# A change to a kernel

A Trainium2 kernel in Tile. Each change is traced through the code before it is run; then its result is given, and at the end why.

## The inputs

From the reference program:

~~~python
D_MODEL = 1024
BATCH = 1
SEQ = 512
DEPTH = 1
NSA_HEADS = 8
NSA_KV_GROUPS = 2
NSA_HEAD_DIM = 64
NSA_WIDTH = NSA_HEADS * NSA_HEAD_DIM
NSA_KV_WIDTH = NSA_KV_GROUPS * NSA_HEAD_DIM
CMP_LEN = 32
CMP_STRIDE = 16
CMP_HIDDEN = 256
SEL_BLOCK = 64
SEL_TOPN = 16
WINDOW = 512
Q_BLOCK = 128
ROPE_THETA = 500000.0
ROPE_DIM = NSA_HEAD_DIM // 4
RET_HEADS = 4
RET_QK_DIM = 128
RET_V_DIM = 256
RET_QK_WIDTH = RET_HEADS * RET_QK_DIM
RET_V_WIDTH = RET_HEADS * RET_V_DIM
RET_CHUNK = 128
RET_ROPE_BASE = 10000.0
RMS_EPS = 1e-6
GN_EPS = 1e-6
PROJ_SIZES = (
    NSA_WIDTH,
    NSA_KV_WIDTH,
    NSA_KV_WIDTH,
    NSA_KV_WIDTH,
    NSA_KV_WIDTH,
    NSA_KV_WIDTH,
    NSA_KV_WIDTH,
    NSA_HEADS * 3,
    NSA_WIDTH,
    RET_QK_WIDTH,
    RET_QK_WIDTH,
    RET_V_WIDTH,
    RET_V_WIDTH,
    D_MODEL,
    D_MODEL,
)
PROJ_TOTAL = sum(PROJ_SIZES)
D_MIX = 2 * D_MODEL
ATTN_WIDTH = D_MIX // 2
SB_HEAD_DIM = 64
SB_HEADS = ATTN_WIDTH // SB_HEAD_DIM
SB_BLOCK = 128
def setup_inputs(seed=0):
    out = dict(first_inputs(seed))
    for name, value in second_inputs(seed + 1).items():
        if name != "x":
            out[name + "_2"] = value
    return out
def setup_inputs(seed=0):
    import zlib
    import numpy as np
    out = dict(_drawn_inputs(seed))
    spreads = {}
    factors = {'b_nsa_gate': 7.661,
     'cmp_pe_k': 8.0,
     'cmp_pe_v': 8.0,
     'ffn1_pre_g_2': 5.284,
     'ffn1_post_g_2': 7.416,
     'mix_pre_g_2': 3.578,
     'conv_b_2': 4.508,
     'd_skip_2': 24.848,
     'ssd_norm_g_2': 6.818,
     'attn_norm_g_2': 7.096,
     'mix_post_g_2': 4.838,
     'xa_pre_g_2': 5.901,
     'mem_g_2': 3.881,
     'xa_post_g_2': 23.727,
     'ffn2_pre_g_2': 105.152,
     'ffn2_post_g_2': 198.532}
    for name, (base, spread) in spreads.items():
        noise = np.random.default_rng([zlib.crc32(name.encode()), seed]).standard_normal(out[name].shape)
        drawn = base * np.exp(spread * noise) if base else spread * noise
        out[name] = __import__('jax').numpy.asarray(drawn.astype(out[name].dtype))
    for name, factor in factors.items():
        out[name] = (out[name] * factor).astype(out[name].dtype)
    return out
~~~

## The kernel

This version passes the check below. Parts that the changes do not touch are left out, as marked.

~~~python
from contextlib import ExitStack
import concourse.bass as bass
import concourse.tile as tile
from concourse import mybir
from concourse._compat import with_exitstack
F32 = mybir.dt.float32
F32R = mybir.dt.float32r
AF = mybir.ActivationFunctionType
ALU = mybir.AluOpType
AX = mybir.AxisListType
PSUM = bass.MemoryType.PSUM
EPS = 1e-6
DELAY = 6500.0
TINY = 1.1754943508222875e-38
S = 512
NT = 4
D = 1024
DFF = 2816
C_ID, C_TRI, C_ALL = 0, 128, 256
B_NCOS, B_NSIN, B_RCOS, B_RSIN, B_DEC = 0, 64, 128, 640, 1152
B_CAUS = 1152 + 4 * 512
B_CMP, B_VALID, B_ALL = B_CAUS + 512, B_CAUS + 640, B_CAUS + 644
C_S = 16 + 4 * 128
@with_exitstack
def block_kernel(ctx, tc, A, out, upto=99):
    nc = tc.nc
    V, ACT, PE, POOL = nc.vector, nc.scalar, nc.tensor, nc.gpsimd
    def pool(name, bufs, space=None, stack=ctx):
        kw = {"space": space} if space is not None else {}
        return stack.enter_context(tc.tile_pool(name=name, bufs=bufs, reuse_waits="tile", **kw))
    constp = pool("const", 1)
    xp = pool("xp", 1)
    wp = pool("wp", 2)
    gp = pool("gp", 2)
    ap_ = pool("act", 1)
    sm = pool("sm", 6)
    hp = pool("hp", 2)
# ... lines 38 to 41 left out
    cst = constp.tile([128, C_ALL], F32, name="cst")
# ... lines 43 to 46 left out
    half = constp.tile([128, 16], F32, name="half")
    V.memset(half, -0.5)
    def bcast(src, n, tile_):
        nc.sync.dma_start(tile_, bass.AP(tensor=src.tensor, offset=src.offset, ap=[[0, 128], [1, n]]))
        return tile_
    def gain(name):
        g = gp.tile([128, D], F32, name="gain")
        src = A[name]
        return bcast(src if len(src.shape) == 1 else src[0], D, g)
    def rpow(v, mul, eps, n=1):
        a = sm.tile([128, 16], F32, name="rp_a", bufs=4)
        V.tensor_scalar(a[:, :n], v, mul, eps, op0=ALU.mult, op1=ALU.add)
        r = sm.tile([128, 16], F32, name="rp_r", bufs=4)
        POOL.tensor_tensor(r[:, :n], a[:, :n], half[:, :n], op=ALU.pow)
        return r[:, :n]
    def split(hi, lo, src, scale=None):
        if scale is None:
            ACT.activation(hi, src, AF.Copy)
            V.tensor_tensor(lo, src, hi.bitcast(F32), op=ALU.subtract)
        else:
            ACT.activation(hi, src, AF.Copy, scale=scale)
            V.scalar_tensor_tensor(lo, src, scale, hi.bitcast(F32), op0=ALU.mult, op1=ALU.subtract)
    def after(ins, *others):
        for o in others:
            tc.add_manual_dep(ins.ins, o.ins.name, mybir.DependencyInfo(mybir.DependencyClass.Sync, mybir.DependencyReason.DATA),
                              reason="one run of float32 products")
    def wraw(src, k0, nk, c0, w, raw=None):
        if raw is None:
            raw = wp.tile([128, 1024], F32, name="raw", bufs=3)
        rv = raw[:, :nk * w].rearrange("p (k c) -> p k c", k=nk)
        nc.sync.dma_start(rv, src[k0 * 128:(k0 + nk) * 128, c0:c0 + w].rearrange("(k p) c -> p k c", p=128))
        return raw, rv
    def wload(src, k0, nk, c0, w, slot=None):
        raw, _ = wraw(src, k0, nk, c0, w)
        n = nk * w
        hi, lo = slot() if slot else (wp.tile([128, 1024], F32R, name="whi"), wp.tile([128, 1024], F32R, name="wlo"))
        split(hi[:, :n], lo[:, :n], raw[:, :n])
        return (hi[:, :n].rearrange("p (k c) -> p k c", k=nk), lo[:, :n].rearrange("p (k c) -> p k c", k=nk))
    clock, pend = [0.0], []
    def tick(n):
        clock[0] += max(107.0, n * 0.42)
        while pend and pend[0][0] <= clock[0]:
            pend.pop(0)[1]()
    def later(delay, f):
        pend.append((clock[0] + delay, f))
    def flush():
        while pend:
            pend.pop(0)[1]()
    turn = {}
    def bank(of=(0, 1, 2, 3)):
        n = turn[of] = turn.get(of, -1) + 1
        return mmp.tile([128, 512], F32, name="mm", tag=f"mm{of[n % len(of)]}")
    def new_act():
        return (ap_.tile([128, NT, 8, 128], F32R, name="a_hi"), ap_.tile([128, NT, 8, 128], F32R, name="a_lo"))
    def act_get(pair, k0=0):
        hi, lo = pair
        def get(k, t0, t1):
            return hi[:, t0:t1, k - k0, :], lo[:, t0:t1, k - k0, :]
        return get
    def proj_T(src, c0, ncols, get, consume, K=8, nt=NT, splits=None, of=(0, 1, 2, 3)):
        first = True
        for cc in range(0, ncols, 256):
# ... lines 109 to 114 left out
            for kc in range(0, K, ks):
                nk = min(ks, K - kc)
                hi, lo = wload(src, kc, nk, c0 + cc, w)
                for si, (t0, t1) in enumerate(spl):
                    for j in range(nj):
                        wj = min(128, w - j * 128)
                        o = banks[j][:wj, t0 * 128:t1 * 128]
                        for k in range(nk):
                            xh, xl = get(kc + k, t0, t1)
                            wh, wl = hi[:, k, j * 128:j * 128 + wj], lo[:, k, j * 128:j * 128 + wj]
                            for n, (a, b) in enumerate(((wh, xh), (wh, xl), (wl, xh))):
                                PE.matmul(o, a, b, start=(kc + k == 0 and n == 0 and si == 0),
                                          stop=(kc + k == K - 1 and n == 2), skip_group_check=True)
                                tick((t1 - t0) * 128)
            for j in range(nj):
                consume(cc // 128 + j, banks[j][:min(128, w - j * 128), :nt * 128])
    def lead_T(groups, get, slots, splits=((0, 2), (2, 4))):
        hls = []
        for src, c0, _ in groups:
            hls.append([wload(src, kc, 4, c0, 256, slots.pop(0)) for kc in (0, 4)])
        banks = [[bank() for _ in range(2)] for _ in groups]
        for si, (t0, t1) in enumerate(splits):
            if si:
                flush()
            for g, (_, _, consume) in enumerate(groups):
                for kc in range(2):
                    hi, lo = hls[g][kc]
                    for j in range(2):
                        for k in range(4):
                            xh, xl = get(kc * 4 + k, t0, t1)
                            wh, wl = hi[:, k, j * 128:j * 128 + 128], lo[:, k, j * 128:j * 128 + 128]
                            for n, (a, b) in enumerate(((wh, xh), (wh, xl), (wl, xh))):
                                PE.matmul(banks[g][j][:, t0 * 128:t1 * 128], a, b, start=(kc + k + n + si == 0),
                                          stop=(kc == 1 and k == 3 and n == 2), skip_group_check=True)
                                tick((t1 - t0) * 128)
                if t1 == NT:
                    for j in range(2):
                        consume(j, banks[g][j])
    def proj_X(src, c0, w, get, consume, K=8, nt=NT, tail=1, kp=2, korder=None, between=None, slots=(), ready=None):
        banks = [bank() for _ in range(nt)]
        nch = (K + kp - 1) // kp
        ko = korder or list(range(K))
        def mms(t, ch, hl):
            for k in range(kp):
                kk = ch * kp + k
                if kk >= K:
                    continue
                xh, xl = get(ko[kk], t, t + 1)
                xh, xl = xh[:, 0, :], xl[:, 0, :]
                wh, wl = hl[0][:, k, :], hl[1][:, k, :]
                for n, (a, b) in enumerate(((xh, wh), (xl, wh), (xh, wl))):
                    PE.matmul(banks[t][:, :w], a, b, start=(kk == 0 and n == 0), stop=(kk == K - 1 and n == 2))
                    tick(w)
        for ch in range(nch - tail):
            hl = wload(src, ko[ch * kp], min(kp, K - ch * kp), c0, w)
            for t in range(nt):
                mms(t, ch, hl)
            if between:
                between(ch)
        slots = (None,) * (tail - len(slots)) + tuple(slots)
        last = ready or [(ch, wload(src, ko[ch * kp], min(kp, K - ch * kp), c0, w, slots[ch - nch])) for ch in range(nch - tail, nch)]
        for t in range(nt):
            for ch, hl in last:
                mms(t, ch, hl)
            consume(t, banks[t][:, :w])
        if between:
            between(nch - 1)
    def transpose_split(src, n, dst_pair, t, scale=None, k0=0, of=None):
        for q in range(0, n, 4):
            m = min(4, n - q)
            if of:
                tp = bank(of).rearrange("p (j q) -> p j q", j=4)
            else:
                tp = tpp.tile([128, 4, 128], F32, name="tp") if q else sp.tile([128, 4, 128], F32, name="s")
            for j in range(m):
                PE.transpose(tp[:, j], src[:, (q + j) // 4, (q + j) % 4 * 128:][:, :128], ident)
            split(dst_pair[0][:, t, k0 + q:k0 + q + m], dst_pair[1][:, t, k0 + q:k0 + q + m], tp[:, :m], scale)
    def halved(v):
        return v.rearrange("p (a b) -> p a b", b=512)
    def prenorm_tile(src, g, pair, t, h=None, delay=None):
        while len(pend) > 1:
            pend.pop(0)[1]()
        if h is None:
            h = halved(hp.tile([128, D], F32, name="h"))
        src, g = halved(src), halved(g)
        ss = sm.tile([128, 1], F32, name="ss")
        ACT.activation(h, src, AF.Square, accum_out=ss)
        r = rpow(ss, 1.0 / D, EPS)
        V.scalar_tensor_tensor(h, src, r, g, op0=ALU.mult, op1=ALU.mult)
        if delay is None:
            transpose_split(h, 8, pair, t)
        else:
            later(delay, lambda: transpose_split(h, 8, pair, t))
    def post_pre(src, K, get, g_post, half_scale, g_pre, fg, last=False, dst=None, korder=None, slots=(), tail=1, delay=DELAY):
        gpost = gain(g_post)
        gpre = None if last else gain(g_pre)
        x_sb = xb["x"]
        sss = [None] * NT
        pair = None if last else (dst() if dst else new_act())
        mul, eps = (4.0 / D, 4.0 * EPS) if half_scale else (1.0 / D, EPS)
        def evac(hf):
            def f(t, bank):
                fgt = fg[:, t if hf == 0 else NT + t % 2]
                ss = sm.tile([128, 2], F32, name=f"pss{t}", bufs=1) if hf == 0 else sss[t]
                sss[t] = ss
                ACT.activation(fgt, bank, AF.Square, accum_out=ss[:, hf:hf + 1])
                V.tensor_tensor(fgt, bank, gpost[:, hf * 512:(hf + 1) * 512], op=ALU.mult)
                if hf == 1:
                    s2 = sm.tile([128, 1], F32, name="s2")
                    V.tensor_tensor(s2, ss[:, 0:1], ss[:, 1:2], op=ALU.add)
                    r = rpow(s2, mul, eps)
                    for q in range(2):
                        xs = x_sb[:, t, q * 512:(q + 1) * 512]
                        V.scalar_tensor_tensor(xs, fg[:, t if q == 0 else NT + t % 2], r, xs, op0=ALU.mult, op1=ALU.add)
                        if last:
                            nc.sync.dma_start(out[0].rearrange("(t p) d -> p t d", p=128)[:, t, q * 512:(q + 1) * 512], xs)
                    if not last:
                        prenorm_tile(x_sb[:, t], gpre, pair, t, None, delay)
            return f
        for hf in range(2):
            proj_X(src, hf * 512, 512, get, evac(hf), K=K, korder=korder, tail=max(tail, len(slots)) if hf else 1, slots=slots if hf else ())
        if delay is None:
            flush()
        return pair
    def store_x():
        x_sb = xb["x"]
        for t in range(NT):
            nc.sync.dma_start(out[0].rearrange("(t p) d -> p t d", p=128)[:, t], x_sb[:, t])
    PAIRS = ((0, 0), (0, 1), (1, 0))
    def first_block():
        st = ExitStack()
        cb = pool("cb", 1, stack=st)
        l1 = pool("l1", 1, stack=st)
# ... lines 248 to 250 left out
        x0 = xp.tile([128, NT, D], F32, name="x_in", tag="x")
        w_in = A["w_in"]
        pair = new_act()
        hs = l1.tile([128, NT, D], F32, name="hs", tag="s3")
        spare = l1.tile([128, 4, 1024], F32R, name="wsl", tag="s1")
        kv_w = []
        for t, slot in enumerate((None, None, lambda: (spare[:, 0], spare[:, 1]), lambda: (spare[:, 2], spare[:, 3]))):
            nc.sync.dma_start(x0[:, t], x2d[:, t])
            if t == 0:
                g0 = gain("norm_pre")
                nc.sync.dma_start(cst, A["c_a"])
            prenorm_tile(x0[:, t], g0, pair, t, halved(hs[:, t]))
            kv_w.append((t, wload(w_in, 2 * t, 2, 512, 512, slot)))
        get = act_get(pair)
        cb_t = cb.tile([128, B_ALL], F32, name="cb_t")
        nc.sync.dma_start(cb_t[:, :B_RCOS], A["c_b"][:, :B_RCOS])
        ncos = cb_t[:, B_NCOS:B_NCOS + 64].rearrange("p (t d) -> p t d", t=4)
        nsin = cb_t[:, B_NSIN:B_NSIN + 64].rearrange("p (t d) -> p t d", t=4)
# ... lines 269 to 273 left out
        bg = cb.tile([128, 24], F32, name="bg")
        bcast(A["b_nsa_gate"], 24, bg)
        qS = l1.tile([128, 8, 512], F32R, name="qS", tag="s1")
        kAB = l1.tile([128, 2, 2, 2, 512], F32R, name="kAB", tag="s2")
        kA, kB = kAB[:, 0], kAB[:, 1]
        vv = n1.tile([128, NT, 2, 128], F32, name="vv")
        kvT = n1.tile([128, 4, 256], F32, name="kvT")
        gate = n1.tile([128, NT, 24], F32, name="gate")
        zn = n1.tile([128, 4, 512], F32, name="zn")
        def rope(xv, nh, t):
            c = ncos[:, t:t + 1, :].to_broadcast([128, nh, 16])
            a = l2.tile([128, 8, 16], F32, name="rp1", bufs=1)
            b = l2.tile([128, 8, 16], F32, name="rp2", bufs=1)
            V.tensor_tensor(a[:, :nh], xv[:, :, 0:16], c, op=ALU.mult)
            V.tensor_tensor(b[:, :nh, 0:8], xv[:, :, 8:16], nsin[:, t:t + 1, 0:8].to_broadcast([128, nh, 8]), op=ALU.mult)
            V.tensor_tensor(b[:, :nh, 8:16], xv[:, :, 0:8], nsin[:, t:t + 1, 8:16].to_broadcast([128, nh, 8]), op=ALU.mult)
            V.tensor_tensor(xv[:, :, 0:16], a[:, :nh], b[:, :nh], op=ALU.add)
        def doubled(xv, nh):
            d = l2.tile([128, 8, 2, 64], F32, name="dbl", tag="p")
            V.tensor_copy(d[:, :nh], xv[:, :, None, :].to_broadcast([128, nh, 2, 64]))
            for q in range(0, nh, 4):
                m = min(4, nh - q)
                tp = tpp.tile([128, 4, 128], F32, name="tp")
                for j in range(m):
                    PE.transpose(tp[:, j], d[:, q + j].rearrange("p a b -> p (a b)"), ident)
                yield q, m, tp
        def kpair(br, g, t, src):
            hi, lo = kA[:, br, g, t * 128:(t + 1) * 128], kB[:, br, g, t * 128:(t + 1) * 128]
            split(hi, lo, src)
        def ev_kv(t, bank):
            kv = l2.tile([128, 8, 64], F32, name="kvt", tag="ta")
# ... lines 305 to 316 left out
        def ev_kw(t, bank):
            kv = l2.tile([128, 8, 64], F32, name="kvt", tag="ta")
            ACT.activation(kv[:, 0:2].rearrange("p a b -> p (a b)"), bank[:, 0:128], AF.Copy)
            ACT.activation(vv[:, t, 1], bank[:, 128:256], AF.Copy)
            V.tensor_tensor(gate[:, t], bank[:, 256:280], bg, op=ALU.add)
            rope(kv[:, 0:2], 2, t)
            for q, m, tp in doubled(kv[:, 0:2], 2):
                for g in range(2):
                    kpair(1, g, t, tp[:, g])
        def ev_q(t, bank):
            qt = l2.tile([128, 8, 64], F32, name="qt", tag="ta")
            ACT.activation(qt.rearrange("p a b -> p (a b)"), bank, AF.Copy, scale=-0.125)
            rope(qt, 8, t)
            for q, m, tp in doubled(qt, 8):
                dst = qS[:, q:q + 4, t * 128:(t + 1) * 128]
                ACT.activation(dst, tp, AF.Copy)
                V.tensor_tensor(dst[64:128], tp[64:128], dst[64:128].bitcast(F32), op=ALU.subtract)
        proj_X(w_in, 512, 512, get, ev_kv, tail=4, ready=kv_w)
# ... lines 335 to 341 left out
        kcA = n1.tile([128, 2, 32], F32R, name="kcA")
        kcB = n1.tile([128, 2, 32], F32R, name="kcB")
        vcD = n1.tile([128, 2, 4, 64], F32, name="vcD")
        Rs, w2 = [], []
        for which in range(2):
            nm = "kv"[which]
            pe16 = n1.tile([16, 128], F32, name="pe16")
            nc.sync.dma_start(pe16, A[f"cmp_pe_{nm}"].rearrange("(j p) d -> j (p d)", p=2))
            w2d = n1.tile([128, 2, 2, 64], F32, name=f"w2{nm}")
# ... lines 351 to 353 left out
            tp = tpp.tile([128, 4, 128], F32, name="tp")
            PE.transpose(tp[:, 0, 0:16], pe16, ident[0:16, 0:16])
            pe2 = n1.tile([128, 16], F32, name=f"pe2{nm}")
            V.tensor_copy(pe2, tp[:, 0, 0:16])
            R = l2.tile([128, 16, 2, 32], F32, name=f"R{nm}", tag="pT")
# ... lines 359 to 364 left out
        hid = op_.tile([128, 512], F32, name="ob")[:, 0:256]
        w1t = l1.tile([128, 2, 2, 1024], F32, name="w1t", tag="s3")
        def hidden(ch):
            kc = ch * 4
            w1 = [wraw(A[f"cmp_w1_{nm}"], kc, 4, 0, 256, w1t[:, ch % 2, e])[1] for e, nm in enumerate("kv")]
            for k in range(4):
                for e in range(2):
                    PE.matmul(hid[64 * e:64 * e + 64], Rs[e][:, kc + k], w1[e][:, k], start=(kc + k == 0), stop=(kc + k == 15),
                              skip_group_check=True)
        proj_X(w_in, 0, 512, get, ev_q, between=hidden)
        h0 = l2.tile([128, 256], F32, name="h0", tag="ta")
        h1 = l2.tile([128, 256], F32, name="h1", tag="ta")
# ... lines 377 to 383 left out
        tp = tpp.tile([128, 4, 128], F32, name="tp")
        for k in range(2):
            PE.transpose(tp[:, k], h0[:, k * 128:(k + 1) * 128], ident)
        hT = n1.tile([128, 2, 64], F32, name="hT")
        V.tensor_copy(hT, tp[:, 0:2, 0:64])
        hr = n1.tile([128, 2, 2, 4, 32], F32, name="hr")
        for k in range(2):
            V.tensor_copy(hr[:, k], tp[:, k, 64:128].rearrange("p (a b) -> p a b", a=2)[:, :, None, :].to_broadcast([128, 2, 4, 32]))
        po = op_.tile([128, 512], F32, name="ob")
# ... lines 393 to 402 left out
        ns, held = [0], []
        def sbank():
            ns[0] += 1
            return bank((3,)) if ns[0] % 3 == 0 else sp.tile([128, 512], F32, name="s")
        def attention(qi):
# ... lines 408 to 414 left out
            pc = l2.tile([128, 8, 32], F32, name="pc", bufs=1)
            V.tensor_tensor(pc, s3, cmpm[:, qi:qi + 1].to_broadcast([128, 8, 32]), op=ALU.add)
            mn = l2.tile([128, 8], F32, name="mn")
# ... lines 418 to 420 left out
            c8 = l2.tile([128, 8], F32, name="c8")
# ... lines 422 to 426 left out
            tp = tpp.tile([128, 4, 128], F32, name="tp")
            for g in range(2):
                PE.transpose(tp[:, g], pc[:, g * 4:(g + 1) * 4].rearrange("p a b -> p (a b)"), ident)
            pTc = l2.tile([128, 2, 128], F32, name="pTc", bufs=1)
# ... lines 431 to 433 left out
            ob = op_.tile([128, 512], F32, name="ob").rearrange("p (a q) -> p a q", a=4)
            def compressed(*others):
                for a in range(4):
                    for e in range(2):
                        h = 2 * a + e
                        m = PE.matmul(ob[64 * e:64 * e + 64, a], vcD[:, h // 4, h % 4], pTc[:, h // 4], start=(a == 0), stop=False,
                                      skip_group_check=True)
                        if h == 0:
                            after(m, *others)
            held.append(compressed)
            nk = qi + 1
            W = nk * 128
            def values(br, a, pT):
                def f(*others):
                    g = a // 2
                    for j in range(nk):
                        for e in range(2):
                            m = PE.matmul(ob[64 * e:64 * e + 64, a], vv[:, j, br, g * 64:(g + 1) * 64], pT[:, e, j], start=False,
                                          stop=(br == 1 and j == nk - 1), skip_group_check=True)
                            if j + e == 0:
                                after(m, *others)
                    if br == 1 and a == 3:
                        zq = zn[:, :, qi * 128:(qi + 1) * 128]
                        V.tensor_tensor(zq, zq, ob, op=ALU.mult)
                return f
            for br in range(2):
                for a in range(4):
                    g = a // 2
                    p = l2.tile([128, 2, 512], F32, name="p")
                    pT = l2.tile([128, 2, 4, 128], F32, name="pT")
                    mn = sm.tile([128, 2], F32, name="mn2")
                    c2 = sm.tile([128, 2], F32, name="c2")
# ... lines 466 to 485 left out
                    for e in range(2):
                        if e == 0 or nk > 2:
                            tp = tpp.tile([128, 4, 128], F32, name="tp") if (e if nk > 2 else a % 2) else bank((2,)).rearrange("p (j q) -> p j q", j=4)
# ... lines 489 to 500 left out
        def ev_zn(j, bank):
            ACT.activation(zn[:, j], bank, AF.Tanh, scale=0.5)
            V.scalar_tensor_tensor(zn[:, j], zn[:, j], 1.0, bank, op0=ALU.add, op1=ALU.mult)
        attention(0)
        proj_T(w_in, 1304, 512, get, ev_zn, of=(0, 1))
# ... lines 506 to 508 left out
        qkr = l1.tile([128, 2, 4, 512], F32, name="qkr", tag="s3")
        qrT, krT = qkr[:, 0], qkr[:, 1]
        def ev_rot(dst):
            def f(j, bank):
                sw = l2.tile([128, 512], F32, name="ra", tag="ta")
                ACT.copy(sw[0:64], bank[64:128])
                ACT.copy(sw[64:128], bank[0:64])
                V.tensor_tensor(sw, sw, rsin, op=ALU.mult)
                V.tensor_tensor(dst[:, j], bank, rcos, op=ALU.mult)
                V.tensor_tensor(dst[:, j], dst[:, j], sw, op=ALU.add)
            return f
        proj_T(w_in, 1816, 512, get, ev_rot(qrT), of=(0, 1))
        proj_T(w_in, 2328, 512, get, ev_rot(krT), of=(0, 1))
        oaP = l1.tile([128, 2, NT, 4, 128], F32R, name="oaP", tag="s2")
# ... lines 523 to 528 left out
        zr = l1.tile([128, NT, 1024], F32, name="zr", tag="s1")
        def ev_zr(c):
            def f(t, bank):
                th = l2.tile([128, 512], F32, name="th")
                ACT.activation(th, bank, AF.Tanh, scale=0.5)
                V.scalar_tensor_tensor(zr[:, t, c * 512:(c + 1) * 512], th, 1.0, bank, op0=ALU.add, op1=ALU.mult)
            return f
        for c in range(2):
            proj_X(w_in, 3864 + c * 512, 512, get, ev_zr(c))
        vr = (xp.tile([128, NT, D], F32R, name="vr_hi", tag="x"), n2.tile([128, NT, D], F32R, name="vr_lo", tag="mb"))
        def ev_vr(c):
            def f(t, bank):
                split(*(v[:, t, c * 512:(c + 1) * 512] for v in vr), bank)
            return f
        for c in range(2):
            proj_X(w_in, 2840 + c * 512, 512, get, ev_vr(c))
        AO = [0, 512, 896, 1152]
        def retention(hp2):
            atts = []
            atl = n2.tile([128, 2, 1280], F32R, name="atl", tag="s4")
            for h in (2 * hp2, 2 * hp2 + 1):
                at = (n2.tile([128, 1280], F32R, name=f"att{h % 2}"), atl[:, h % 2])
                for j in range(NT):
                    W = 512 - 128 * j
                    sb = sp.tile([128, 512], F32, name="s")
                    PE.matmul(sb[:, :W], krT[:, h, j * 128:(j + 1) * 128], qrT[:, h, j * 128:], start=True, stop=True)
                    a = l2.tile([128, 512], F32, name="th")
# ... lines 556 to 558 left out
            for i in range(NT):
                ob = op_.tile([128, 512], F32, name="ob") if i % 2 else tpp.tile([128, 4, 128], F32, name="tp").rearrange("p a b -> p (a b)")
# ... lines 561 to 567 left out
                stt = l2.tile([128, 2, 6], F32, name="bst")
                mv = l2.tile([128, 2, 2], F32, name="bmv")
# ... lines 570 to 573 left out
                on = l2.tile([128, 2, 256], F32, name="on", tag="th")
# ... lines 575 to 580 left out
        ma = n2.tile([128, 8, 512], F32, name="ma", tag="s4")
        def ev_tanh(dst):
            def f(j, bank):
                ACT.activation(dst[:, j], bank, AF.Tanh, scale=0.5)
            return f
        mb = n2.tile([128, 8, 512], F32, name="mb")
        proj_T(w_in, 4888, 1024, get, ev_tanh(ma))
        proj_T(w_in, 5912, 1024, get, ev_tanh(mb))
        def ev_a(j, bank):
            V.scalar_tensor_tensor(ma[:, j], ma[:, j], 1.0, bank, op0=ALU.add, op1=ALU.mult)
# ... lines 591 to 594 left out
        mg = (l1.tile([128, NT, 8, 128], F32R, name="mg_hi", tag="s1"), l1.tile([128, NT, 8, 128], F32R, name="mg_lo", tag="s3"))
        def ev_b(j, bank):
            V.scalar_tensor_tensor(mb[:, j], mb[:, j], 1.0, bank, op0=ALU.add, op1=ALU.mult)
            V.tensor_tensor(mb[:, j], mb[:, j], ma[:, j], op=ALU.add)
            v = mb[:, j].rearrange("p (t q) -> p t q", t=NT)
            split(mg[0][:, :, j, :], mg[1][:, :, j, :], v, scale=0.5)
        proj_T(A["w_ret_o"], 0, 1024, act_get(obT), ev_b)
        xb["x"] = xp.tile([128, NT, D], F32, name="x_sb", tag="x")
        nc.sync.dma_start(xb["x"], x2d)
        fg = n2.tile([128, 6, 512], F32, name="fg", tag="s4")
        two = lambda a, b: lambda: (n2.tile([128, 1024], F32R, name="wsl", tag=a), n2.tile([128, 1024], F32R, name="wsl", tag=b))
        wmb = {}
        def of_mb(i):
            def f():
                if not wmb:
                    wmb[0] = n2.tile([128, 4, 1024], F32R, name="wmb", tag="mb")
                return wmb[0][:, 2 * i], wmb[0][:, 2 * i + 1]
            return f
# ... lines 613 to 615 left out
    def ffn(pair, n, nxt, last=False):
        st = ExitStack()
        l1 = pool(f"f{n}a", 1, stack=st)
        l2 = pool(f"f{n}b", 2, stack=st)
        get = act_get(pair)
        w_gu, w_dn = A[f"ffn{n}_w_gu_2"][0], A[f"ffn{n}_w_down_2"][0]
        KF = DFF // 128
        hid = [[l1.tile([128, 2, 512], F32R, name=f"hid_{x}{f}") for x in ("hi", "lo")] for f in range(KF // 2)]
        sg = {}
        def ev_g(f0):
            def f(j, bank):
                s = l2.tile([128, 512], F32, name="sg")
                ACT.activation(s, bank, AF.Silu)
                sg[f0 + j] = s
            return f
        def ev_u(f0):
            def f(j, bank):
                s = sg.pop(f0 + j)
                V.tensor_tensor(s, s, bank, op=ALU.mult)
                split(hid[f0 // 2][0][:, j], hid[f0 // 2][1][:, j], s)
            return f
        def hget(k, t0, t1):
            return [x[:, k % 2, t0 * 128:t1 * 128].rearrange("p (t q) -> p t q", q=128) for x in hid[k // 2]]
        def slot(i):
            return lambda: [l1.tile([128, 1024], F32R, name="wsl", tag=f"hid_{x}{i}") for x in ("hi", "lo")]
# ... lines 641 to 644 left out
        fg = l1.tile([128, 6, 512], F32, name="fg")
# ... lines 646 to 648 left out
    def mixer(pair, st):
        l1 = pool("m1", 1, stack=st)
# ... lines 651 to 653 left out
        get = act_get(pair)
        w = A["w_in_2"][0]
        cw = d1.tile([68, 128], F32, name="cw")
# ... lines 657 to 659 left out
        tp = tpp.tile([128, 4, 128], F32, name="tp")
        PE.transpose(tp[:, 0, 0:68], cw, ident[0:68, 0:68])
        cwT = l1.tile([128, 68], F32, name="cwT")
        V.tensor_copy(cwT, tp[:, 0, 0:68])
        small = d1.tile([128, 3, 16], F32, name="small")
# ... lines 665 to 667 left out
        ones = l1.tile([128, 128], F32, name="ones")
        V.memset(ones, 1.0)
        cs_ = d1.tile([128, C_S], F32, name="cs_")
        nc.sync.dma_start(cs_, A["c_s"])
        own = cs_[0:64, 0:16]
        selR = d1.tile([128, 4, 128], F32R, name="selR")
        ACT.copy(selR, cs_[:, 16:].rearrange("p (c s) -> p c s", c=4))
        xsT = l1.tile([128, 8, 512], F32, name="xsT", tag="u1")
        bcT = d1.tile([128, 4, 512], F32, name="bcT")
        def ev_conv(j, bank):
            acc = d2.tile([128, 512], F32, name="cacc", tag="t2a")
            ACT.activation(acc, bank, AF.Identity, scale=cwT[:, 36 + j:37 + j], bias=cwT[:, 48 + j:49 + j])
            for k in (2, 1, 0):
                sh = 3 - k
                V.scalar_tensor_tensor(acc[:, sh:], bank[:, :512 - sh], cwT[:, k * 12 + j:k * 12 + j + 1], acc[:, sh:],
                                       op0=ALU.mult, op1=ALU.add)
            ACT.activation(xsT[:, j] if j < 8 else bcT[:, j - 8], acc, AF.Silu)
        wu2 = l1.tile([128, 4, 1024], F32R, name="wu2", tag="u2")
# ... lines 686 to 688 left out
        dtr = d1.tile([128, NT, 16], F32, name="dtr")
        w16 = d1.tile([128, 8, 32], F32R, name="w16")
# ... lines 691 to 697 left out
        dts = d2.tile([32, 512], F32, name="dts", tag="t2a")
        V.tensor_copy(dts, bk[:32])
        tp = tpp.tile([128, 4, 128], F32, name="tp")
# ... lines 701 to 704 left out
        def d64(name):
            return d1.tile([128, NT * 16], F32, name=name)
# ... lines 707 to 720 left out
        ea = d1.tile([128, 1, 16], F32, name="ea")
# ... lines 722 to 725 left out
        pa = op_.tile([128, 512], F32, name="ob")
# ... lines 727 to 736 left out
        tp = tpp.tile([128, 4, 128], F32, name="tp")
        PE.transpose(tp[0:64, 0], acs, ident)
        aTh, aTl = d1.tile([64, 1, 128], F32R, name="aTh"), d1.tile([64, 1, 128], F32R, name="aTl")
        split(aTh, aTl, tp[0:64, 0:1])
        rows = d1.tile([128, 16, 128], F32R, name="rows")
# ... lines 742 to 744 left out
        xtok = l1.tile([128, NT, D], F32, name="xtok", tag="u2")
        for c in range(NT):
            for q4 in range(2):
                tp = tpp.tile([128, 4, 128], F32, name="tp")
# ... lines 749 to 751 left out
        def per_head(v64, c, g):
            return v64[:, c * 16 + g * 8:c * 16 + g * 8 + 8][:, :, None].to_broadcast([128, 8, 64])
        gssd = gain("ssd_norm_g_2")
        H = [None, None]
        for c in range(NT):
            sl = slice(c * 128, (c + 1) * 128)
            xdt = d1.tile([128, 2, 8, 64], F32, name="xdt")
            xdec = d1.tile([128, 2, 8, 64], F32, name="xdec")
# ... lines 760 to 764 left out
            tp = tpp.tile([128, 4, 128], F32, name="tp")
# ... lines 766 to 769 left out
            bcb = d2.tile([128, 4, 128], F32, name="bcb")
            ACT.copy(bcb[:, 0:2], tp[:, 0:2])
            V.tensor_tensor(bcb[:, 2:4], tp[:, 2:4], tri[:, None, :].to_broadcast([128, 2, 128]), op=ALU.mult)
            for g in range(2):
                yd = op_.tile([128, 512], F32, name="ob")
                for hq in range(2):
                    h0 = g * 8 + hq * 4
                    sb = sp.tile([128, 512], F32, name="s")
                    s3 = sb.rearrange("p (a b) -> p a b", a=4)
                    PE.matmul(s3, selR[:, c], rows[:, h0:h0 + 4], start=True, stop=True)
                    E = d2.tile([128, 4, 128], F32, name="E", tag="t2a")
# ... lines 781 to 791 left out
                if c > 0:
                    yo = op_.tile([128, 512], F32, name="ob")
                    PE.matmul(yo, bcT[:, 2 + g, sl], H[g].rearrange("p h d -> p (h d)"), start=True, stop=True)
                    tm = d1.tile([128, 512], F32, name="ytm")
                    V.tensor_tensor(tm.rearrange("p (h d) -> p h d", h=8), yo.rearrange("p (h d) -> p h d", h=8), per_head(eacs, c, g), op=ALU.mult)
                    V.tensor_tensor(y, y, tm, op=ALU.add)
                if c < NT - 1:
                    stp = op_.tile([128, 512], F32, name="ob")
                    PE.matmul(stp, bcb[:, g], xdec[:, g].rearrange("p h d -> p (h d)"), start=True, stop=True)
                    Hn = H[g] or d1.tile([128, 8, 64], F32, name=f"H{g}")
# ... lines 802 to 807 left out
        vv = l1.tile([128, NT, D], F32, name="vv", tag="u1")
        vl = l1.tile([32, 128], F32, name="vl")
        V.memset(vl[0:8], 0.0)
        def ev_v(c):
            def f(t, bank):
                ACT.copy(vv[:, t, c * 512:(c + 1) * 512], bank)
            return f
        for c in range(2):
            proj_X(w, 2048 + c * 512, 512, get, ev_v(c))
        vb2 = d1.tile([128, 2, D], F32, name="vb2", tag="bcT")
        vb = [d1.tile([128, D], F32, name="vb0", tag="xdt"), d1.tile([128, D], F32, name="vb1", tag="xdec"), vb2[:, 0], vb2[:, 1]]
# ... lines 819 to 825 left out
        zs = l1.tile([128, NT, D], F32, name="zs", tag="u3")
        def ev_z(g):
            def f(t, bank):
                zsl = zs[:, t, g * 512:(g + 1) * 512]
                ACT.activation(zsl, bank, AF.Tanh, scale=0.5)
                V.scalar_tensor_tensor(zsl, zsl, 1.0, bank, op0=ALU.add, op1=ALU.mult)
                y = xtok[:, t, g * 512:(g + 1) * 512]
                V.tensor_tensor(zsl, zsl, y, op=ALU.mult)
                ss = sm.tile([128, 1], F32, name="ss")
                ACT.activation(y, zsl, AF.Square, accum_out=ss)
                r = rpow(ss, 1.0 / 512, 4.0 * EPS)
                V.scalar_tensor_tensor(zsl, zsl, r, gssd[:, g * 512:(g + 1) * 512], op0=ALU.mult, op1=ALU.mult)
            return f
        def spare():
            t = d1.tile([128, 2, 1024], F32R, name="wsl", tag="rows")
            return t[:, 0], t[:, 1]
# ... lines 842 to 845 left out
        tp = tpp.tile([128, 4, 128], F32, name="tp")
        PE.transpose(tp[:, 0, 0:32], vl, ident[0:32, 0:32])
        vlT = l1.tile([128, NT, 8], F32, name="vlT")
# ... lines 849 to 854 left out
        oaF = l1.tile([128, 8, 512], F32, name="oaF", tag="u2")
        tc.keep_in_program_order(ACT.preload_act_table_set("sigmoid_and_others"))
        own1 = a1.tile([128, 512], F32, name="own1")
        V.memset(own1[:, 0:384], 0.0)
        V.tensor_copy(own1[:, 384:512], tri)
        less1 = a1.tile([128, 1], F32, name="less1")
        V.memset(less1, -1.0)
        sq = a1.tile([128, 512], F32, name="sq")
        GROUPS = (((0, 0), (1, 128)), ((2, 0),), ((3, 0),))
        nb, held = [0], []
        def score_bank(p):
            nb[0] += 1
            return bank((2,)) if p < 7 and nb[0] % 3 == 0 else sp.tile([128, 512], F32, name="s")
        def values(p, segs, aTs, ob):
            def f(*others):
                pv = [(0, 0, 2, 0), (1, 1, 1, 2)] if len(segs) == 2 else [(segs[0][0], j, 1, j) for j in range(segs[0][0] + 1)]
                first = True
                for i, j, n, o in pv:
                    for e in range(2):
                        h = 2 * p + e
                        m = pe(PE.matmul(ob[64 * e:64 * e + 64, i * 128:(i + n) * 128], vv[:, j, h * 64:(h + 1) * 64], aTs[e][:, o:o + n],
                                         start=(i == 0), stop=(n == 2 or j == i), skip_group_check=True))
                        if first:
                            after(m, *others)
                            first = False
                if segs is GROUPS[-1]:
                    for i in range(NT):
                        sl = slice(i * 128, (i + 1) * 128)
                        ACT.activation(oaF[:, p, sl], ob[:, sl], AF.Identity, bias=vlT[:, i, p:p + 1])
                    if p == 0:
                        ACT.activation(sq, oaF[:, p], AF.Square)
                    else:
                        q2 = a1.tile([128, 512], F32, name="q2")
                        ACT.activation(q2, oaF[:, p], AF.Square)
                        V.tensor_tensor(sq, sq, q2, op=ALU.add)
            return f
        pinned = [True]
        def pe(m):
            return tc.keep_in_program_order(m) if pinned[0] else m
        QK = {}
        def projections():
            for p in range(8):
                Q = qk.tile([128, 2, 512], F32R, name="Q")
                K = [qk.tile([128, 2, 512], F32R, name=f"K{i}") for i in range(2)]
                QK[p] = Q, K
                for nm, c0, scale in (("q", 0, 0.125), ("k", 1024, None)):
                    hi = a1.tile([128, 512], F32R, name=f"{nm}h")
                    lo = a1.tile([128, 512], F32R, name=f"{nm}l")
                    wh, wl = wload(w, 0, 8, c0 + p * 128, 128)
                    o = bank((0, 1))
                    for k in range(8):
# ... lines 906 to 908 left out
                        if k == 7:
                            split(hi, lo, o, scale)
                            for r in range(2):
                                for e in range(2):
# ... lines 913 to 915 left out
                                    else:
                                        for i, x in enumerate((hi, lo)):
                                            nc.sync.dma_start(K[i][64 * r:64 * r + 64, e].bitcast(F32), x[rows].bitcast(F32))
                        yield
        stream = projections()
        def steps(n):
            for _ in range(n):
                next(stream, None)
        def score(p, segs, e):
            Q, K = QK[p]
            T = segs[-1][1] + (segs[-1][0] + 1) * 128
            sb = score_bank(p)
            first = True
            for i, off in segs:
                W = (i + 1) * 128
                for n, k in enumerate(K):
                    pe(PE.matmul(sb[:, off:off + W], Q[:, e, i * 128:(i + 1) * 128], k[:, e, :W], start=first, stop=(n == 1),
                                 skip_group_check=True))
                    first = False
            l = a2.tile([128, 512], F32, name="l", bufs=3)
            ACT.activation(l[:, :T], sb[:, :T], AF.Sigmoid, scale=-1.0)
            E = a2.tile([128, 512], F32, name="E", bufs=5)
            for off, W in (((0, 128), (128, 256)) if len(segs) == 2 else ((0, T),)):
                rev = slice(off + W - 1, (off - 1) if off else None, -1)
                last = V.tensor_tensor_scan(E[:, rev], l[:, rev], own1[:, 511:(511 - W) if W < 512 else None:-1], 1.0,
                                            op0=ALU.mult, op1=ALU.max)
            return E, last
        def turned(p, segs, Es, last):
            n = segs[-1][1] // 128 + segs[-1][0] + 1
            own, rest = (slice(0, 3, 2), slice(1, 2)) if len(segs) == 2 else (slice(n - 1, n), slice(0, n - 1))
            aTs = []
            for e in range(2):
                tp = tpp.tile([128, 4, 128], F32, name="tp") if e == 0 or p == 7 else bank((3,)).rearrange("p (j q) -> p j q", j=4)
                for j in range(n):
                    m = pe(PE.transpose(tp[:, j], Es[e][:, j * 128:(j + 1) * 128], ident))
                    if e + j == 0 and not pinned[0]:
                        after(m, last)
                aT = a2.tile([128, 4, 128], F32, name="aT", bufs=4)
                (V.tensor_copy if e else ACT.copy)(aT[:, rest], tp[:, rest])
# ... lines 955 to 959 left out
            if held:
                held.pop()(*(() if pinned[0] else (last,)))
            if segs is GROUPS[0]:
                obs[0] = op_.tile([128, 512], F32, name="ob")
# ... lines 964 to 966 left out
        ORDER = "sss.s..Rs.sR...R.........".replace(" ", "")
# ... lines 968 to 980 left out
        held.pop()()
        osT = new_act()
        for t in range(NT):
            transpose_split(halved(zs[:, t]), 8, osT, t, of=(0, 1))
        sb = sp.tile([128, 512], F32, name="s")
        PE.matmul(sb, ones, sq, start=True, stop=True)
        att.close()
        rstd = l1.tile([128, 3, 512], F32, name="rstd", tag="u3")
# ... lines 989 to 994 left out
        V.scalar_tensor_tensor(r0, r1, 1.5, r0, op0=ALU.add, op1=ALU.mult)
        x1 = pool("mx1", 1, stack=st)
        oaT = (x1.tile([128, NT, 8, 128], F32R, name="oat_hi", tag="v1"), x1.tile([128, NT, 8, 128], F32R, name="oat_lo", tag="v2"))
        for k in range(8):
            V.scalar_tensor_tensor(oaF[:, k], oaF[:, k], cwT[:, 60 + k:61 + k], r0, op0=ALU.mult, op1=ALU.mult)
            split(oaT[0][:, :, k], oaT[1][:, :, k], oaF[:, k].rearrange("p (t q) -> p t q", t=NT))
        memT = (x1.tile([128, 2, 8, 128], F32R, name="memT_hi"), x1.tile([128, 2, 8, 128], F32R, name="memT_lo"))
        gm = gain("mem_g_2")
        for t in range(2):
            mt = wp.tile([128, 1024], F32, name="raw", bufs=3)
            nc.sync.dma_start(mt, A["mem_2"][0, t * 128:(t + 1) * 128, :])
            prenorm_tile(mt, gm, memT, t)
        fg = l1.tile([128, 6, 512], F32, name="fg", tag="u2")
        tails = [lambda: [x1.tile([128, 1024], F32R, name=f"wsl{i}") for i in range(2)]]
        g1, g2 = act_get(osT), act_get(oaT, 8)
        wo = A["w_out_2"][0]
        order = list(range(8, 16)) + list(range(8))
        return l1, x1, memT, post_pre(wo, 16, lambda k, t0, t1: g1(k - 8, t0, t1) if k >= 8 else g2(k + 8, t0, t1), "mix_post_g_2", False,
                                "xa_pre_g_2", fg, dst=lambda: (l1.tile([128, NT, 8, 128], F32R, name="xh_hi", tag="u1"),
                                                               l1.tile([128, NT, 8, 128], F32R, name="xh_lo", tag="u3")), korder=order, slots=tails, tail=3)
    def memory(memT, x1):
        kT = ap_.tile([128, 2, 8, 256], F32R, name="kT", tag="a_hi")
        vm = ap_.tile([128, 2, 2, D], F32R, name="vm", tag="a_lo")
        gmT = act_get(memT)
        def ev_k(j, bank):
            split(kT[:, 0, j], kT[:, 1, j], bank)
        def ev_v(c):
            def f(t, bank):
                split(*(vm[:, i, t, c * 512:(c + 1) * 512] for i in range(2)), bank)
            return f
        wkv = A["xa_wkv_2"][0]
        proj_T(wkv, 0, 1024, gmT, ev_k, nt=2)
        for c in range(2):
            proj_X(wkv, 1024 + c * 512, 512, gmT, ev_v(c), nt=2)
        return kT, vm
    def cross(pair, l1, x1, kT, vm, st):
        get = act_get(pair)
        flush()
        qT = [x1.tile([128, 8, 512], F32R, name="qT", tag=f"v{i}") for i in (1, 2)]
        PTh = l1.tile([128, 4, 2, 512], F32R, name="PTh", tag="u2")
        PTl = []
        def ev_q(j, bank):
            split(qT[0][:, j], qT[1][:, j], bank, 1.0 / 16)
        oT = (l1.tile([128, NT, 8, 128], F32R, name="xo_hi", tag="u1"), l1.tile([128, NT, 8, 128], F32R, name="xo_lo", tag="u3"))
        proj_T(A["xa_wq_2"][0], 0, 512, get, ev_q)
        for hq in range(2):
            for qi in range(NT):
                sb = sp.tile([128, 512], F32, name="s")
# ... lines 1043 to 1049 left out
                nm = sm.tile([128, 2], F32, name="nm2")
                V.tensor_reduce(nm, s3, axis=AX.X, op=ALU.max, negate=True)
                p = x1.tile([128, 2, 256], F32, name="px", tag=f"wsl{qi % 2}")
                sums = sm.tile([128, 2], F32, name="sx")
# ... lines 1054 to 1058 left out
                tp = tpp.tile([128, 4, 128], F32, name="tp")
# ... lines 1060 to 1062 left out
                if qi == 0:
                    PTl.append(x1.tile([128, 2, 2, 512], F32R, name="PTl", tag=("memT_hi", "memT_lo")[hq]))
# ... lines 1065 to 1068 left out
            for h in (hq * 2, hq * 2 + 1):
                for e in range(2):
                    ob = op_.tile([128, 512], F32, name="ob")
# ... lines 1072 to 1076 left out
        fg = l1.tile([128, 6, 512], F32, name="fg", tag="u2")
        wpt = {}
        def of(tag, i):
            def f():
                if tag not in wpt:
                    wpt[tag] = x1.tile([128, 4, 1024], F32R, name="wpt", tag=tag)
                return wpt[tag][:, 2 * i], wpt[tag][:, 2 * i + 1]
            return f
        return post_pre(A["xa_wo_2"][0], 8, act_get(oT), "xa_post_g_2", False, "ffn2_pre_g_2", fg,
                        slots=[of("v1", 0), of("v1", 1), of("v2", 0), of("v2", 1)])
    pair = first_block()
    if upto == 1:
        return store_x()
    pair = ffn(pair, 1, "mix_pre_g_2")
    if upto == 2:
        return store_x()
    st = ExitStack()
    l1, x1, memT, pair = mixer(pair, st)
    if upto == 3:
        st.close()
        return store_x()
    kT, vm = memory(memT, x1)
    pair = cross(pair, l1, x1, kT, vm, st)
# ... lines 1100 to 1102 left out
    ffn(pair, 2, None, last=True)
_INS = ['x', 'norm_pre', 'w_in', 'b_nsa_gate', 'cmp_pe_k', 'cmp_w1_k', 'cmp_w2_k', 'cmp_pe_v', 'cmp_w1_v', 'cmp_w2_v',
# ... lines 1105 to 1108 left out
_OUTS = [((1, 512, 1024), 'float32')]
# ... lines 1110 to 1124 left out
    def angles(inv):
        ang = (pos[:, None] * inv[None, :]).astype(f32)
        return np.cos(ang).astype(f32), np.sin(ang).astype(f32)
# ... lines 1128 to 1142 left out
def kernel(**inputs):
# ... lines 1144 to 1152 left out
    for name, a in given.items():
        arrays[f"in_{name}_dram"] = a
        args[name] = nc.dram_tensor(f"in_{name}_dram", a.shape, _mybir.dt.from_np(a.dtype), kind="ExternalInput").ap()
    o = nc.dram_tensor("out_0_dram", _OUTS[0][0], _mybir.dt.float32, kind="ExternalOutput").ap()
# ... lines 1157 to 1161 left out
~~~

## The check

Each version is built for the chip and then run in the instruction-level simulator with its race detector on. The run must end, and the outputs must be finite and agree with the reference within bounds. A version can fail by a data race, a semaphore race, a deadlock, NaN or inf, wrong values, a read of memory that it has not written, or a refusal by the build. The simulator fills memory that was never written with NaN and refuses most reads of bytes that still belong to an earlier tile. Tile gives a tile its slot at its first write; tiles of one tag take their slots in the order in which the code first writes them, while other ready work may be reordered; a deadlock over slots is found when the kernel is built.

## Change 1, to the kernel above

~~~diff
--- before.py
+++ after.py
@@ -205,7 +205,7 @@
             transpose_split(h, 8, pair, t)
         else:
             later(delay, lambda: transpose_split(h, 8, pair, t))
-    def post_pre(src, K, get, g_post, half_scale, g_pre, fg, last=False, dst=None, korder=None, slots=(), tail=1, delay=DELAY):
+    def post_pre(src, K, get, g_post, half_scale, g_pre, fg, last=False, dst=None, korder=None, slots=(), tail=1, delay=DELAY, between=None):
         gpost = gain(g_post)
         gpre = None if last else gain(g_pre)
         x_sb = xb["x"]
@@ -232,7 +232,8 @@
                         prenorm_tile(x_sb[:, t], gpre, pair, t, None, delay)
             return f
         for hf in range(2):
-            proj_X(src, hf * 512, 512, get, evac(hf), K=K, korder=korder, tail=max(tail, len(slots)) if hf else 1, slots=slots if hf else ())
+            proj_X(src, hf * 512, 512, get, evac(hf), K=K, korder=korder, tail=max(tail, len(slots)) if hf else 1, slots=slots if hf else (),
+                   between=None if hf else between)
         if delay is None:
             flush()
         return pair
@@ -995,15 +996,19 @@
         V.scalar_tensor_tensor(r0, r1, 1.5, r0, op0=ALU.add, op1=ALU.mult)
         x1 = pool("mx1", 1, stack=st)
         oaT = (x1.tile([128, NT, 8, 128], F32R, name="oat_hi", tag="v1"), x1.tile([128, NT, 8, 128], F32R, name="oat_lo", tag="v2"))
-        for k in range(8):
+        memT = (x1.tile([128, 2, 8, 128], F32R, name="memT_hi"), x1.tile([128, 2, 8, 128], F32R, name="memT_lo"))
+        def scaled(k):
             V.scalar_tensor_tensor(oaF[:, k], oaF[:, k], cwT[:, 60 + k:61 + k], r0, op0=ALU.mult, op1=ALU.mult)
             split(oaT[0][:, :, k], oaT[1][:, :, k], oaF[:, k].rearrange("p (t q) -> p t q", t=NT))
-        memT = (x1.tile([128, 2, 8, 128], F32R, name="memT_hi"), x1.tile([128, 2, 8, 128], F32R, name="memT_lo"))
-        gm = gain("mem_g_2")
-        for t in range(2):
-            mt = wp.tile([128, 1024], F32, name="raw", bufs=3)
-            nc.sync.dma_start(mt, A["mem_2"][0, t * 128:(t + 1) * 128, :])
-            prenorm_tile(mt, gm, memT, t)
+        def between(ch):
+            for k in ((0, 1, 2), (3, 4, 5), (6, 7))[ch] if ch < 3 else ():
+                scaled(k)
+            if ch == 3:
+                gm = gain("mem_g_2")
+                for t in range(2):
+                    mt = wp.tile([128, 1024], F32, name="raw", bufs=3)
+                    nc.sync.dma_start(mt, A["mem_2"][0, t * 128:(t + 1) * 128, :])
+                    prenorm_tile(mt, gm, memT, t)
         fg = l1.tile([128, 6, 512], F32, name="fg", tag="u2")
         tails = [lambda: [x1.tile([128, 1024], F32R, name=f"wsl{i}") for i in range(2)]]
         g1, g2 = act_get(osT), act_get(oaT, 8)
@@ -1011,7 +1016,8 @@
         order = list(range(8, 16)) + list(range(8))
         return l1, x1, memT, post_pre(wo, 16, lambda k, t0, t1: g1(k - 8, t0, t1) if k >= 8 else g2(k + 8, t0, t1), "mix_post_g_2", False,
                                 "xa_pre_g_2", fg, dst=lambda: (l1.tile([128, NT, 8, 128], F32R, name="xh_hi", tag="u1"),
-                                                               l1.tile([128, NT, 8, 128], F32R, name="xh_lo", tag="u3")), korder=order, slots=tails, tail=3)
+                                                               l1.tile([128, NT, 8, 128], F32R, name="xh_lo", tag="u3")), korder=order, slots=tails, tail=3,
+                                between=between)
     def memory(memT, x1):
         kT = ap_.tile([128, 2, 8, 256], F32R, name="kT", tag="a_hi")
         vm = ap_.tile([128, 2, 2, D], F32R, name="vm", tag="a_lo")
~~~

### Trace

1. The diff, hunk by hunk.
- Hunk 1: `post_pre` gains a parameter `between=None`. No buffer is touched.
- Hunk 2: `between` is passed to `proj_X` for `hf == 0` only.
- Hunk 3: the `oaF` scaling and the split into `oaT` (tags `v1`, `v2`) move into `scaled(k)`, called from `between(0..2)`. The `mem_g_2` gain (pool `gp`, tag `gain`, 2 slots), the `mt` loads (tag `raw`, 3 slots) and `prenorm_tile` into `memT` (tags `h`, `ss`, `rp_a`, `rp_r`, PSUM `s` and `tp`) move into `between(3)`. `fg` (tag `u2`, shared with `oaF`) is now declared before that work is traced.
- Hunk 4: the mixer's `post_pre` call passes `between`.

2. When is `between` called? With `K=16`, `kp=2`, `nch = 8` and `tail=1` for `hf == 0`, the loop `for ch in range(nch - tail)` runs ch 0 to 6 and calls `between(ch)` after each chunk's matmuls. The final `between(nch - 1)` is `between(7)`. Chunks 0, 1, 2 give k (0,1,2), (3,4,5), (6,7). Chunk 3 does the memory work. Chunks 4 to 7 take the empty tuple, because the conditional binds as `(...)[ch] if ch < 3 else ()`. All eight k are scaled once.

3. Is `oaT` written before the matmuls read it? `order = [8..15, 0..7]`, and `mms` calls `get(ko[kk], ...)`. Chunks 0 to 3 have `ko` 8 to 15, so `g1(k - 8)` reads `osT`. Chunk 4 has `ko[8] = 0`, so `g2(0 + 8)` with `k0 = 8` reads `oaT[:, t, 0]`. Chunk 7 reads `oaT` columns 6 and 7. All `scaled` calls are traced by the end of chunk 2, ahead of chunk 4, so the reads follow their writes.

4. Tag `u2`: `oaF` holds the single slot of `l1`. The first write of `fg` is `ACT.activation(fgt, bank, AF.Square, ...)` in `evac(0)`, called by `consume` after chunk 7. The last readers of `oaF` are `scaled(0..7)`, which need `r0`, `cwT` and the fresh slots `v1`, `v2`. None of them depends on `fg`, so `oaF` is released in time. The same holds for `r0`, which apparently lives in `rstd` (tag `u3`; lines 989 to 994 are left out): its last read is `scaled(7)`, well before `xh_lo` is first written in `hf == 1`.

5. Tag `raw`, 3 slots: the order becomes chunks 0 to 3, `mt0`, `mt1`, chunk 4. Each `wload` raw tile is released by its `split`, which waits on a `whi`/`wlo` slot freed by earlier matmuls. `mt` is released by the last reader in `prenorm_tile`, `V.scalar_tensor_tensor(h, src, r, g, ...)` with `g = gm`. So `mt0` and `mt1` hold two of the three `raw` slots until `gm` exists. That ties this tag to step 6.

6. Tag `gain`: `gp = pool("gp", 2)` and `gp.tile([128, D], F32, name="gain")` give two slots under one tag. A tile gets its slot at its first write, the `bcast` DMA, in code order.
- Before the change the order was `gssd`, `gm`, `gpost`, `gpre`. `gm` was released by the two memory prenorms, which needed neither `gpost` nor `gpre`.
- After the change `post_pre` first runs `gpost = gain(g_post)` and `gpre = None if last else gain(g_pre)`. `last` is False, so both are written. `gm = gain("mem_g_2")` comes third, inside `between(3)`.
- `gpost` and `gpre` take both slots once `gssd` and the earlier gain are released. `gm` needs one of them released.

7. When are they released? `gpost` is read by `V.tensor_tensor(fgt, bank, gpost[:, hf * 512:(hf + 1) * 512], ...)` for `hf` 0 and 1, last at `hf == 1`, `t == 3`. `gpre` is read in `prenorm_tile(x_sb[:, t], gpre, ...)`, also in `hf == 1`. So the `gm` DMA cannot run until the whole second half of the projection has finished its matmuls.

8. Does that half depend on `gm`? It needs the weight loads of chunks 4 to 7 of `hf == 0` and all of `hf == 1`.
- Tag `raw`: if `mt0` and `mt1` are written and held, one slot remains. Chunk 4 takes it, its split frees it, chunk 5 follows. By data alone this tag does not close a cycle. If the sync queue keeps the code order, the `gm` DMA stands ahead of `mt0`, `mt1` and the chunk 4 load and blocks them all; other ready work may be reordered, so this path is possible rather than certain.
- Tag `h` (`hp = pool("hp", 2)`): the memory prenorms pass `h=None`, so `h` tiles 1 and 2 come from `hp.tile(..., name="h")`. Their first write, `ACT.activation(h, src, AF.Square, accum_out=ss)`, needs only `mt`. Their release needs `V.scalar_tensor_tensor(h, src, r, g, ...)` with `gm`, then the transposes. Both `h` slots are therefore held until `gm` arrives.

9. Follow the `h` tag into `hf == 1`. `evac(1)` at t = 0 calls `prenorm_tile(x_sb[:, 0], gpre, pair, 0, None, delay)`, which needs a third `h` tile and finds no slot. `gpre` is thus never released without `gm`. The only exit is `gpost`, released at t = 3. That needs `ACT.activation(fgt, bank, ...)` and the multiply into `fg[:, NT + t % 2]`, which for t = 2, 3 wait for the `xs` updates of t = 0, 1, which need `r = rpow(s2, mul, eps)`.

10. Can those `rpow` calls get slots? `rp_r` has `bufs=4`. The memory prenorms hold two `rp_r` tiles, since `r` is read by the instruction that needs `gm`. Then in order: post t0 takes slot 3 and is released by its `xs` updates. Prenorm t0's `r` comes next in the tag, and its write needs `ss` from the Square into the third `h`, which has no slot. Post t1's `r` follows it in the tag's first-write order, so it cannot be written earlier. The `xs` update for t = 1 is stuck, `fg[:, 5]` is never freed for t = 3, and the last read of `gpost` never runs.

11. The cycle in full: `gm` waits for `gpost` or `gpre`; `gpre` waits for an `h` slot; `gpost` at t = 3 waits for `xs` of t = 1, which waits for `rp_r` order behind prenorm t0, which waits for an `h` slot; both `h` slots wait for `gm`. Every link follows from the printed slot counts and the in-tag write order, so no schedule escapes it.

12. Remaining places. PSUM: `transpose_split` without `of` uses `s` and `tp`, not `mm0` to `mm3`, so the four open accumulation groups keep their bits. Space: no tile is added. Operands and engines are unchanged from the moved lines. `pend` is not extended, as `delay` is None for the memory prenorms.

13. Weighing. Data order, indices and PSUM use close cleanly in steps 2 to 5 and 12. The third live `gain` tile in a two-slot pool gives a slot cycle, certain by steps 9 to 11. A deadlock over slots is found at build, before any simulation, so the forecast is a deadlock.

Verdict before the run: it deadlocks (chance of passing: 4 in 100).

### Result

The version deadlocked.

~~~text
DeadlockException: Deadlock detected!
Tile gain_10816 (needed by I-10817, InstDMACopy from kernel.py::50) is waiting for a slot of tag 'gain' (without tag= or offset=, a tile's tag is its name) of pool 'gp' (bufs=2); all of that tag's slots are held by gain_10662, gain_10664.
Tile h_11198 (needed by I-11200, InstActivation from kernel.py::201) is waiting for a slot of tag 'h' (without tag= or offset=, a tile's tag is its name) of pool 'hp' (bufs=2); all of that tag's slots are held by h_10820, h_10844.
Tile raw_11470 (needed by I-11471, InstDMACopy from kernel.py::77) is waiting for a slot of tag 'raw' (without tag= or offset=, a tile's tag is its name) of pool 'wp' (bufs=3); all of that tag's slots are held by raw_10818, raw_10842, raw_11426.
Tile whi_11428 (needed by I-11430, InstActivation from kernel.py::64) is waiting for a slot of tag 'whi' (without tag= or offset=, a tile's tag is its name) of pool 'wp' (bufs=2); all of that tag's slots are held by whi_11348, whi_11378.
If the tiles on a line above must be live at the same time, raise bufs= for their tag or give some of them another tag.
  line 1163, in kernel: with _tile.TileContext(nc) as tc:
~~~

## Trying a fix

Step 11 found this cycle. `gain_10816` is `gm`; `gain_10662` and `gain_10664` are `gpost` and `gpre`. `h_11198` is post prenorm t0's tile, behind memory tiles `h_10820` and `h_10844`; `raw_10818` and `raw_10842` are `mt`. Tracing `gm` ahead of `post_pre` restores the working order.

~~~diff
--- before.py
+++ after.py
@@ -1001,9 +1001,9 @@
             V.scalar_tensor_tensor(oaF[:, k], oaF[:, k], cwT[:, 60 + k:61 + k], r0, op0=ALU.mult, op1=ALU.mult)
             split(oaT[0][:, :, k], oaT[1][:, :, k], oaF[:, k].rearrange("p (t q) -> p t q", t=NT))
+        gm = gain("mem_g_2")
         def between(ch):
             for k in ((0, 1, 2), (3, 4, 5), (6, 7))[ch] if ch < 3 else ():
                 scaled(k)
             if ch == 3:
-                gm = gain("mem_g_2")
                 for t in range(2):
                     mt = wp.tile([128, 1024], F32, name="raw", bufs=3)
~~~

The `gain` order is again `gssd`, `gm`, `gpost`, `gpre`. `gpost` takes the slot that `gssd` leaves, and `gpre` waits only for the two memory prenorms of chunk 3. Those need `mt`, `h` and PSUM slots, none of which waits for `gpre`, first read in `hf == 1`. No space is added. The remaining risk is a second fault in the interleaved work, hidden by the deadlock; the traced dependencies show none. Chance of passing: 88 in 100.

The patched version passed the check.

The pass confirms that with `gm = gain("mem_g_2")` traced first, the slot cycle is gone and no second fault shows in the check; the patched version was not run on a chip. The patch cures the fault. The scaling, the `mt` loads and the prenorms stay in `between`. Only the load of `gm` is taken back out of the move, and `gpre` waits for the memory prenorms, as in the original kernel. No other printed place needs mending.

## Why change 1 failed

The rule comes from the code's `bufs` and the message: live tiles of one tag cannot outnumber its slots, and they take them in the order of their first writes. In the original kernel `gm` was written before `gpost` and `gpre`, and its readers needed neither. The build stops while the instructions are being ordered, so no program exists and nothing reaches a chip.

The trace in hindsight. Step 6 decided it, with three live `gain` tiles against two slots; steps 8 and 9 added the `h` link, and the message bears both out. The message also bears on the sync-queue doubt of step 8: `raw_11426`, numbered after the third `h` tile, holds a slot, so later weight loads were not blocked behind the `gm` DMA. The `rp_r` link of step 10 is a wait for first-write order, not for a full tag, so the message's slot lines do not name it; that `gain_10662` is still held agrees with it. Step 4 rested on left-out lines for `r0`. The patched version passes with `fg` and `pair` declared where change 1 had them, so neither declaration was at fault.

To carry over. When work is moved into a callback inside another routine, list again the first-write order of every tag it allocates from, and count the live tiles against `bufs`. Check that no holder's last reader needs a slot that the moved work keeps until its own tile arrives.
